# A change to a kernel

A Trainium2 kernel in Tile. Each change is traced through the code before it is run; then its result is given, and at the end why.

## The inputs

From the reference program:

~~~python
D_MODEL = 1024
BATCH = 1
SEQ = 256
DEPTH = 1
GRID_W = 64
CTX_LEN = 256
HEAD_DIM = 64
EPS = 1e-6
ATTN_HEADS = 8
ATTN_KV_HEADS = 2
ATTN_GROUP = ATTN_HEADS // ATTN_KV_HEADS
ATTN_WIDTH = ATTN_HEADS * HEAD_DIM
ATTN_KV_WIDTH = ATTN_KV_HEADS * HEAD_DIM
Q_BLOCK = 128
ROPE_THETA = 10000.0
HYENA_WIDTH = 256
HYENA_ORDER = 2
HYENA_SHORT = 3
HYENA_BANDS = 16
HYENA_POS_DIM = 1 + 2 * HYENA_BANDS
HYENA_FILTER_HIDDEN = 64
HYENA_DECAY_TARGET = 1e-2
HYENA_FAST_DECAY = 0.3
HYENA_SLOW_DECAY = 1.5
RWKV_HEADS = 4
RWKV_WIDTH = RWKV_HEADS * HEAD_DIM
RWKV_DECAY_RANK = 64
RWKV_ICLR_RANK = 64
RWKV_GATE_RANK = 128
RWKV_GN_EPS = 64e-5
RWKV_SPLITS = (RWKV_WIDTH, RWKV_WIDTH, RWKV_WIDTH, 2 * RWKV_DECAY_RANK, 2 * RWKV_ICLR_RANK, RWKV_GATE_RANK)
RWKV_PROJ = 3 * RWKV_WIDTH + 2 * RWKV_DECAY_RANK + 2 * RWKV_ICLR_RANK + RWKV_GATE_RANK
LRU_WIDTH = 256
LRU_BLOCKS = 4
LRU_BLOCK = LRU_WIDTH // LRU_BLOCKS
LRU_CONV = 4
LRU_C = 8.0
N_BRANCH = 4
N_GROUPS = 4
~~~

## The kernel

This version passes the check below. Parts that the changes do not touch are left out, as marked.

~~~python
import math
from contextlib import ExitStack
import numpy as np
import concourse.bass as bass
import concourse.tile as tile
from concourse import mybir
from concourse._compat import with_exitstack
F32 = mybir.dt.float32
F32R = mybir.dt.float32r
I32 = mybir.dt.int32
AF = mybir.ActivationFunctionType
ALU = mybir.AluOpType
AX = mybir.AxisListType
PSUM = bass.MemoryType.PSUM
D = 1024
S = 256
EPS = 1e-6
NE = 16
NSTAT = 2
RANK = [(0, 0, 128), (1, 0, 128), (2, 0, 96), (3, 0, 64), (3, 64, 64), (4, 0, 64), (4, 64, 64), (5, 0, 64),
        (2, 96, 32), (5, 64, 32), (5, 96, 32), (6, 0, 32), (6, 32, 32), (6, 64, 32)]
NGRP = NSTAT + 1 + max(g for g, _, _ in RANK)
assert len(RANK) == NE - NSTAT
NGRP += NGRP % 2
_PV = {}
def _pv_layout():
    off = 0
    for name, n in (
        ("c", 8), ("cc", 8), ("ada_b", 48), ("q_norm", 1), ("k_norm", 1),
        ("hcw", 18), ("hcb", 6), ("fb1", 1), ("fb2", 1), ("skip", 4),
        ("mu", 18), ("w0", 4), ("a0", 4), ("k_k", 2), ("k_a", 2), ("r_k", 2),
        ("ln_w", 2), ("ln_b", 2), ("lcw", 8), ("lcb", 2), ("lba", 4), ("lbx", 4), ("lam", 4),
    ):
        _PV[name] = (off, n)
        off += n
    return off
_NPV = _pv_layout()
def _cols(v):
    return np.ascontiguousarray(v.reshape(-1, 128).T)
def _pack_params(i):
    z = np.zeros(64, np.float32)
    parts = [
        _cols(i["c"]), _cols(i["c_ctx"]), _cols(i["ada_b"]),
        _cols(np.concatenate([i["q_norm"].ravel()] * 2)), _cols(np.concatenate([i["k_norm"].ravel()] * 2)),
        _cols(i["hy_conv_w"]), _cols(i["hy_conv_b"]),
        _cols(np.concatenate([z, i["hy_fb1"].ravel()])), _cols(np.concatenate([i["hy_fb2"].ravel(), z])),
        _cols(i["hy_skip"]), _cols(i["rw_mu"]), _cols(i["rw_w0"]), _cols(i["rw_a0"]),
        _cols(i["rw_k_k"]), _cols(i["rw_k_a"]), _cols(i["rw_r_k"]), _cols(i["rw_ln_w"]), _cols(i["rw_ln_b"]),
        _cols(i["lru_conv_w"]), _cols(i["lru_conv_b"]), _cols(i["lru_ba"]), _cols(i["lru_bx"]), _cols(i["lru_lambda"]),
    ]
    return np.ascontiguousarray(np.concatenate(parts, axis=1), dtype=np.float32)
_CN = {}
_CN_OFF = [0]
def _consts():
    outs = ([], [], [])
    def add(name, a, g=0):
        a = np.asarray(a, np.float32)
        if a.shape[0] < 128:
            a = np.concatenate([a, np.zeros((128 - a.shape[0],) + a.shape[1:], np.float32)])
        a = a.reshape(128, -1)
        _CN[name] = (sum(b.shape[1] for b in outs[g]), a.shape[1])
        outs[g].append(a)
    def add2(name, a):
        add(name, a, 1)
    def add3(name, a):
        add(name, a, 2)
# ... lines 67 to 75 left out
    _FEAT = np.ascontiguousarray(feat.T, dtype=np.float32)
# ... lines 77 to 82 left out
    sT = np.zeros((64, 256))
# ... lines 84 to 87 left out
        sT[d] = -sn[:, a, f] if h == 0 else sn[:, a, f]
# ... lines 89 to 114 left out
    tt = np.arange(64)
# ... lines 116 to 126 left out
    row = lambda v: np.broadcast_to(np.asarray(v, np.float32), (128, len(v)))
# ... lines 128 to 133 left out
    rb, rc = np.zeros(NE), np.zeros(NE)
    for r, (g, o, n) in enumerate(RANK):
        rb[r], rc[r] = 128 * (NSTAT + g) + o, n
# ... lines 137 to 139 left out
_CONST, _CONSTH, _CONSTL = _consts()
T_Q, T_K, T_V, T_HY, T_R, T_RK, T_RV, T_W1, T_A1, T_G1, T_LG, T_LX, T_GT = (
    0, 4, 5, 6, 12, 14, 16, 18, 19, 20, 21, 23, 25)
def _tile_w_in(w):
    w = w.reshape(D, 7296)
    q = w[:, :512].reshape(D, 2, 4, 64).transpose(0, 2, 1, 3).reshape(D, 512)
    w = np.concatenate([q, w[:, 512:]], 1)
    return np.ascontiguousarray(w.reshape(8, 128, 57, 128).transpose(2, 1, 0, 3).reshape(57, 128, 1024))
def _tile_ada(w):
    return np.ascontiguousarray(w.reshape(8, 128, 12, 512).transpose(2, 1, 0, 3).reshape(12, 128, 4096))
def _blockdiag(i):
    out = np.zeros((128, 2, 2, 2, 128), np.float32)
    for a, name in enumerate(("lru_wa", "lru_wx")):
        w = i[name].reshape(2, 4, 64, 64)
        for d in range(2):
            for n in range(4):
                h = n % 2
                out[h * 64:h * 64 + 64, a, d, n // 2, h * 64:h * 64 + 64] = w[d, n]
    return out.reshape(128, 1024)
def _attn_rows(w):
    return np.ascontiguousarray(w.reshape(2, 4, 64, D).transpose(1, 0, 2, 3).reshape(512, D))
def _filter_pack(i):
    out = np.zeros((128, 1024), np.float32)
    out[:64] = i["hy_f3"].reshape(64, 1024)
    out[64:97, :256] = _FEAT
    out[64:97, 256:320] = i["hy_f1"].reshape(33, 64)
    out[64:128, 320:384] = i["hy_f2"].reshape(64, 64)
    return out
# ... lines 168 to 171 left out
        "ada": _tile_ada(i["ada_w"]), "w_in": _tile_w_in(i["w_in"]),
# ... lines 173 to 185 left out
class _Slots:
    def __init__(self, tc):
        self.tc = tc
        self.tag_of = {}
        self.last = {}
    def tile(self, pool, shape, dt, name, tag=None, bufs=1):
        tag = tag or name
        t = pool.tile(shape, dt, name=name, tag=tag, bufs=bufs)
        self.tag_of[t.tensor.name] = (pool.name, tag)
        return t
    def note(self, o, ins):
        n = getattr(getattr(o, "tensor", None), "name", None)
        key = self.tag_of.pop(n, None)
        if key is None:
            return
        if key in self.last:
            self.tc.add_manual_dep(ins.ins, self.last[key].ins.name, mybir.DependencyInfo(
                mybir.DependencyClass.NoSync, mybir.DependencyReason.SCHED_ONLY), reason="slots in order")
        self.last[key] = ins
class _Eng:
    def __init__(self, eng, slots):
        self._e, self._s = eng, slots
    def __getattr__(self, n):
        f = getattr(self._e, n)
        def g(*a, **k):
            r = f(*a, **k)
            self._s.note(k["out"] if "out" in k else a[0], r)
            if k.get("accum_out") is not None:
                self._s.note(k["accum_out"], r)
            return r
        return g
def body(ctx, tc, I, out, dbg=None, upto=None):
    nc = tc.nc
    P = 128
    dbg = dbg or {}
    slots = _Slots(tc)
    V, A, G, T, SP = (_Eng(e, slots) for e in (nc.vector, nc.scalar, nc.gpsimd, nc.tensor, nc.sync))
    mul, add, sub = ALU.mult, ALU.add, ALU.subtract
    def tap(name, ap):
        if name in dbg:
            nc.sync.dma_start(dbg[name], ap)
    def pool(name, stack, side="left", space=None):
        k = {"space": space} if space else {"side": side}
        return stack.enter_context(tc.tile_pool(name=name, bufs=1, **k))
    cp = pool("const", ctx)
    sy, sw, smix, sps = (ctx.enter_context(ExitStack()) for _ in range(4))
    yp = pool("branches", sy)
    wp = pool("wstream", sw)
    mp = pool("mix", smix, side="right")
    ps = pool("psum", sps, space=PSUM)
    RAW, HI = 2, 3
    B2, B4, O2, O4 = 19, 3, 6, 2
    def alloc(pool_, shape, tag, bufs, dt=F32):
        def f(name, dt=dt):
            return slots.tile(pool_, [P] + shape, dt, name, tag, bufs)
        return f
    b2, b4, b8 = alloc(mp, [512], "b2", B2), alloc(mp, [32, 32], "b4", B4), alloc(mp, [32, 64], "b8", 2)
    o2, o4 = alloc(mp, [512], "o2", O2), alloc(mp, [1024], "o4", O4)
    pj_, mm_, mo_ = alloc(ps, [512], "pj", 2), alloc(ps, [512], "mm", 4), alloc(ps, [512], "mo", 2)
    def pj():
        return pj_("pj")
    def mm():
        return mm_("mm")
    def mo():
        return mo_("mo")
    def act(o, i, f=AF.Copy, **k):
        A.activation(out=o, in_=i, func=f, **k)
    def stt(o, a, s, b, op0=mul, op1=add, eng=V):
        eng.scalar_tensor_tensor(out=o, in0=a, scalar=s, in1=b, op0=op0, op1=op1)
    def ts(o, a, s1, s2=None, op0=mul, op1=add, eng=V):
        if s2 is None:
            eng.tensor_scalar(out=o, in0=a, scalar1=s1, scalar2=None, op0=op0)
        else:
            eng.tensor_scalar(out=o, in0=a, scalar1=s1, scalar2=s2, op0=op0, op1=op1)
    def tt(o, a, b, op=mul, eng=V):
        eng.tensor_tensor(out=o, in0=a, in1=b, op=op)
    def cpy(o, i):
        V.tensor_copy(out=o, in_=i)
    def red(o, i, op=add):
        V.tensor_reduce(out=o, in_=i, axis=AX.X, op=op)
    def mmul(o, l, r, start=True, stop=True, shared=False):
        T.matmul(out=o, lhsT=l, rhs=r, start=start, stop=stop, skip_group_check=shared)
    def small(name, shape, bufs=1, p_=cp, dt=F32):
        return slots.tile(p_, [P] + shape, dt, name, name, bufs)
    NCA = 258
# ... lines 271 to 274 left out
    xin = slots.tile(mp, [P, 4, D], F32, "xin", "b16", 1)
    A.dma_start(xin[:, 0:2], I["ctx"].rearrange("(a p) d -> p a d", p=P))
    A.dma_start(xin[:, 2:4], I["x"].rearrange("(a p) d -> p a d", p=P))
    hfp, hydx, dft = b4("hfp"), b4("hydx"), b4("dft")
    hfp, hydx, dft = (q.rearrange("p a b -> p (a b)") for q in (hfp, hydx, dft))
# ... lines 280 to 282 left out
    A.dma_start(cst[:, NCA:], I["cst"][:, NCA:])
    def pc(name):
        o, n = _PV[name]
        return pv[:, o:o + n]
    def cn(name):
        o, n = _CN[name]
        return cst[:, o:o + n]
    ident = cn("ident")
    def tr(o, i):
        T.transpose(out=o, in_=i, identity=ident[:i.shape[0], :i.shape[0]])
    def rsqrt(y, x, tag=""):
        act(y, x, AF.Sqrt)
        V.reciprocal(out=y, in_=y)
        t = small("rsq" + tag, [16], 1)[:, :x.free_size()]
        tt(t, y, y)
        tt(t, t, x)
        ts(t, t, -0.5, 1.5)
        tt(y, y, t)
    def head_rsqrt(sqs, scale, eps, n, psa, big, tag):
        na = n // 128
        nt = len(sqs)
        pn = psa()
        for i, sq in enumerate(sqs):
            for a in range(na):
                c = (i * na + a) * 2
                mmul(pn[:, c:c + 2], sq[:, a * 128:(a + 1) * 128], cn("blk2"))
        k = 2 * nt * na
        x, y = small("hrx" + tag, [16])[:, :k], small("hry" + tag, [16])[:, :k]
        ts(x, pn[:, :k], scale, eps)
        rsqrt(y, x, tag)
        yb = big("hrb")
        if len(yb.shape) == 3:
            yb = yb.rearrange("p a b -> p (a b)")
        yb = yb.rearrange("p (k h d) -> p k h d", h=2, d=64)[:, :k // 2]
        cpy(yb, y.rearrange("p (a h) -> p a h", h=2).unsqueeze(3).to_broadcast([P, k // 2, 2, 64]))
        r = []
        for i in range(nt):
            pb = psa()
            for a in range(na):
                mmul(pb[:, a * 128:(a + 1) * 128], yb[:, i * na + a].rearrange("p h d -> p (h d)"), ident)
            r.append(pb[:, :n])
        return r
    sT = small("sT", [8, 32])
    V.memset(sT, 0.0)
    th = small("th", [16])
    act(th, pv[:, 0:16], AF.Tanh, scale=0.5)
    ts(th, th, 0.5, 0.5)
    tt(sT[:, :, 0:2], pv[:, 0:16].rearrange("p (v j) -> p j v", v=2), th.rearrange("p (v j) -> p j v", v=2))
    adaT = small("adaT", [48, 2])
    def rawt():
        return slots.tile(wp, [P, 1024], F32, "raw", "raw", RAW)
    def ada_block(b, psa):
        pa = psa()
        for q in range(4):
            w = rawt()
            SP.dma_start(w, I["ada"][b, :, q * 1024:(q + 1) * 1024])
            for jj in range(2):
                j = 2 * q + jj
                for g in range(4):
                    mmul(pa[32 * g:32 * g + 32, :128], sT[:, j, :],
                         w[:, jj * 512 + g * 128:jj * 512 + g * 128 + 128], j == 0, j == 7)
        row = small("arow", [128])
        act(row, pa[:, :128])
        pt = psa()
        tr(pt[:, :128], row)
        tt(adaT[:, 4 * b:4 * b + 4, :], pt[:, :128].rearrange("p (g r) -> p g r", r=32)[:, :, 0:2],
           pc("ada_b")[:, 4 * b:4 * b + 4].unsqueeze(2).to_broadcast([P, 4, 2]), add)
    ss, rs = small("ss", [4]), small("rs", [4])
    for a in range(4):
        junk = b8("junk").rearrange("p a b -> p (a b)")[:, :D]
        act(junk, xin[:, a], AF.Square, accum_out=ss[:, a:a + 1])
    ts(ss, ss, 1.0 / D, EPS)
# ... lines 355 to 357 left out
    for b in range(4):
        ada_block(b, mm)
    sc1 = small("sc1", [8, 2])
    ts(sc1, adaT[:, 8:16, :], 1.0, None, add)
    hcx = [[slots.tile(wp, [P, 8, 256], F32R, f"h{s_}{q}", f"h{s_}{q}", 1) for q in range(2)] for s_ in range(2)]
    for j in range(8):
        pt = mm()
        for a in range(4):
            tr(pt[:, a * 128:(a + 1) * 128], xin[:, a, j * 128:(j + 1) * 128])
        h = b2("hf").rearrange("p (a b) -> p a b", a=2)
        for s_ in range(2):
            v = 1 - s_
            act(h[:, s_], pt[:, s_ * 256:(s_ + 1) * 256], AF.Identity, scale=sc1[:, j, v:v + 1], bias=adaT[:, j, v:v + 1])
            cpy(hcx[s_][0][:, j], h[:, s_])
            tt(hcx[s_][1][:, j], h[:, s_], hcx[s_][0][:, j].bitcast(F32), sub, eng=G if s_ == 0 else V)
    ones = small("ones", [128])
    V.memset(ones, 1.0)
    MAGIC = 12582912.0
    def sine(o, p, b, rows):
        a_ = b2("sin")[rows]
        a, k = a_[:, :256], a_[:, 256:]
        ts(a, p, b, None, add)
        ts(k, a, 1.0 / (2 * math.pi), MAGIC)
        ts(k, k, MAGIC, None, sub)
        stt(a, k, -6.28125, a)
        stt(a, k, -(2 * math.pi - 6.28125), a)
        ts(a, a, 3.1415925, -3.1415925, ALU.min, ALU.max)
        act(o, a, AF.Sin)
    lo_, hi_ = slice(0, 64), slice(64, 128)
    hh = b2("hh")
    pf = mm()
    mmul(pf[hi_, :256], hfp[64:97, 256:320], hfp[64:97, 0:256])
    sine(hh[hi_, :256], pf[hi_, :256], pc("fb1")[hi_], hi_)
    pf = mm()
    mmul(pf[lo_, :256], hfp[hi_, 320:384], hh[hi_, :256])
    sine(hh[lo_, :256], pf[lo_, :256], pc("fb2")[lo_], lo_)
    hdec = hydx[:, 0:512].rearrange("p (a c) -> p a c", a=2)
    dft3 = dft.rearrange("p (a f) -> p a f", a=2)
    dfx = hydx[:, 512:1024].rearrange("p (a f) -> p a f", a=2)
    spec = slots.tile(yp, [P, 2, 5, 256], F32, "spec", "spec", 1)
    for o in range(2):
        hsd = b8("hsd").rearrange("p (q a d) t -> p q a (d t)", q=2, a=2).rearrange("p q a (d c) -> p q a d c", d=2)
        hn, sd = hsd[:, 0], hsd[:, 1]
        pt = mm()
        for a in range(2):
            pf = mm()
            mmul(pf, hh[lo_, a * 128:a * 128 + 128], hfp[lo_, o * 512:(o + 1) * 512])
            tt(hn[:, a], pf.rearrange("p (d c) -> p d c", d=2), hdec[:, a:a + 1].to_broadcast([P, 2, 256]))
            ab = b2("hab")
            act(ab, hn[:, a].rearrange("p d c -> p (d c)"), AF.Abs)
            mmul(pt, ones, ab, a == 0, a == 1)
        V.memset(hn[0:1, 0, 1], 0.0)
        rc = b2("hrc")
        act(rc[:, 256:], pt[:, :256])
        tt(rc[:, 256:], pt[:, 256:], rc[:, 256:], add)
        V.reciprocal(out=rc[:, :256], in_=rc[:, 256:])
        rb = rc[:, :256].unsqueeze(1).to_broadcast([P, 2, 256])
        tt(sd[:, 0], hn[:, :, 0], hn[:, :, 1], add, eng=G)
        tt(sd[:, 1], hn[:, :, 0], hn[:, :, 1], sub, eng=G)
        pA, pC, pD = mm(), mm(), mm()
        for f in range(2):
            for a in range(2):
                mmul(pA[:, f * 256:f * 256 + 256], dft3[:, a, f * 128:f * 128 + 128], sd[:, 0, a], a == 0, a == 1)
            for a in range(2):
                mmul(pC[:, f * 256:f * 256 + 256], dfx[:, a, 0:128] if f == 0 else dft3[:, a, 384:512], sd[:, 1, a], a == 0, a == 1)
        for a in range(2):
            mmul(pD[:, :256], dfx[:, a, 128:256], sd[:, 0, a], a == 0, a == 1)
        tt(spec[:, o, 0:2], pA.rearrange("p (f c) -> p f c", f=2), rb)
        tt(spec[:, o, 2:4], pC.rearrange("p (f c) -> p f c", f=2), rb)
        tt(spec[:, o, 4], pD[:, :256], rc[:, :256])
    cnt = [0]
    def split(w, hf):
        hi = slots.tile(wp, [P, 512], F32R, "whi", "whi", HI)
        lo = slots.tile(wp, [P, 512], F32R, "wlo", "wlo", HI)
        w = w[:, hf * 512:hf * 512 + 512]
        act(hi, w)
        cnt[0] += 1
        tt(lo, w, hi.bitcast(F32), sub, eng=G if cnt[0] % 3 else V)
        return hi, lo
    def proj(tile_i, both):
        w = rawt()
        SP.dma_start(w, I["w_in"][tile_i])
        p = pj()
        for hf in range(2):
            hi, lo = split(w, hf)
            for s_ in ((0, 1) if both else (1,)):
                o = p[:, s_ * 256:(s_ + 1) * 256] if both else p[:, 0:256]
                for jj in range(4):
                    j = 4 * hf + jj
                    ws = slice(jj * 128, (jj + 1) * 128)
                    mmul(o, hi[:, ws], hcx[s_][0][:, j], j == 0 and s_ == (0 if both else 1), False, both)
                    mmul(o, hi[:, ws], hcx[s_][1][:, j], False, False, both)
                    mmul(o, lo[:, ws], hcx[s_][0][:, j], False, j == 7, both)
        return p if both else p[:, 0:256]
# ... lines 452 to 455 left out
    def shift_mix(o, p, m, n):
        o3 = o.rearrange("p (n t) -> p n t", n=n)
        p3 = p.rearrange("p (n t) -> p n t", n=n)
        act(o, p, AF.Copy, scale=muc[:, m:m + 1])
        stt(o3[:, :, 1:], p3[:, :, :-1], mu[:, m:m + 1], o3[:, :, 1:])
        stt(o3[:, :, :-1], p3[:, :, 1:], mu[:, 9 + m:10 + m], o3[:, :, :-1])
    rwa = b2("rwa")
    rw2, ra2 = rwa[:, :256], rwa[:, 256:]
    rg2 = slots.tile(mp, [P, 256], F32, "rg2", "rg2", 1)
# ... lines 465 to 482 left out
    for i in range(2):
        shift_mix(vT[i], proj(T_RV + i, True), 4 + i, 2)
    sqs = []
    for i in range(2):
        act(kk[i], kT[i], AF.Copy, scale=pc("k_k")[:, i:i + 1])
        sq = b2("sq")
        act(sq, kk[i], AF.Square)
        sqs.append(sq)
    for i, pb in enumerate(head_rsqrt(sqs, 1.0, 1e-12, 512, mm, b4, "r")):
        tt(kk[i], pb, kk[i])
    rT = [slots.tile(mp, [P, 256], F32, f"rT{i}", f"rT{i}", 1) for i in range(2)]
    for i in range(2):
        shift_mix(rT[i], proj(T_R + i, False), i, 1)
    gs = slots.tile(mp, [P, 256], F32, "gs", "gs", 1)
# ... lines 497 to 499 left out
    RtT = [[slots.tile(mp, [P, 256], F32, f"rt{d}{i}", f"rt{d}{i}", 1) for i in range(2)] for d in range(2)]
    fch = [slots.tile(mp, [P, 2, 8], F32, f"f{d}", f"f{d}", 1) for d in range(2)]
    kds = [slots.tile(mp, [P, 256], F32, f"kds{i}", f"kds{i}", 1) for i in range(2)]
    Xs = slots.tile(mp, [P, 32, 2, 64], F32, "Xs", "b16", 1)
    QX = b8("QX").rearrange("p (d h i t q) s -> p d h i t q s", d=2, i=2, h=2, t=2)
    AT1 = slots.tile(mp, [P, 16, 32], F32, "AT1", "at1", 1)
# ... lines 506 to 508 left out
    def natural(src, name, big, psa, n=4):
        o = big(name).rearrange("p (a c) -> p a c", a=4)
        pb = psa()
        for a in range(n):
            tr(pb[:, a * 128:(a + 1) * 128], src[:, a * 128:(a + 1) * 128])
        act(o.rearrange("p a c -> p (a c)"), pb)
        return o
    Vn = [natural(vT[i], f"Vn{i}", b2, mm) for i in range(2)]
    vX = [slots.tile(mp, [P, 256], F32, f"vX{i}", f"vX{i}", 1) for i in range(2)]
# ... lines 518 to 520 left out
    for i in range(2):
        for d in range(2):
# ... lines 523 to 528 left out
            L = b2("L")
# ... lines 530 to 604 left out
        rows = slice(32 * q, 32 * q + 32)
        V.transpose(out=Lq[rows], in_=Xs[rows, :, 0, 32 * (q % 2):32 * (q % 2) + 32].rearrange("p m t -> p t m"))
# ... lines 607 to 612 left out
    VA, VB = b4("VA"), b4("VB")
    V.transpose(out=VA.rearrange("p m i -> p i m"), in_=Xq)
    V.transpose(out=VB.rearrange("p m c -> p c m"), in_=Xq.rearrange("p i c -> p c i"))
    TT = b8("TT")
# ... lines 617 to 646 left out
    py = [mm()[:, :256].rearrange("p (i t s) -> p i t s", i=2, t=2) for c in range(2)]
    ydone = [0, 0]
    for step in range(8):
        st = []
        for d in range(2):
# ... lines 652 to 663 left out
            zs = slots.tile(mp, [P, 2, 128], F32, "zs", "zs", 2)
# ... lines 665 to 667 left out
        for d, c8, t_, c, cs_, m0, zs in st:
# ... lines 669 to 673 left out
            Us = slots.tile(mp, [P, 2, 128], F32, "Us", "Us", 2)
            act(Us[cs_].rearrange("p i v -> p (i v)"), pu[cs_, :256])
            us.append(Us)
        for (d, c8, t_, c, cs_, m0, zs), Us in zip(st, us):
            old = St[d]
            if step < 7:
# ... lines 680 to 688 left out
                s1 = slots.tile(mp, [P, 2, 128], F32, f"St{d}", f"St{d}", 2)
# ... lines 690 to 724 left out
    yrw = slots.tile(yp, [P, 2, 256], F32, "yrw", "yrw", 1)
# ... lines 726 to 742 left out
    V.reciprocal(out=l2, in_=l2)
# ... lines 744 to 757 left out
    ylr = slots.tile(yp, [P, 2, 256], F32, "ylr", "ylr", 1)
# ... lines 759 to 762 left out
        act(xc, p, AF.Identity, scale=lcw[:, 2 + i:3 + i], bias=pc("lcb")[:, i:i + 1])
# ... lines 764 to 810 left out
    def rope(x):
        pr = mo()[:, :256]
        mmul(pr, rot, x)
        t = o2("rop")[:, :256]
        tt(t, pr, rps)
        tt(x, x, rpc, eng=G)
        tt(x, x, t, add, eng=G)
    rope(kf[:, 256:])
    vs = o2("vs")
    act(vs, proj(T_V, True))
    vn = natural(vs, "vn", o2, mo)
    yat = slots.tile(yp, [P, 4, 256], F32, "yat", "yat", 1)
    for i in range(4):
        p = proj(T_Q + i, False)
        qs = o2("qf")
        q_, sq = qs[:, :256], qs[:, 256:]
        act(sq, p, AF.Square)
        act(q_, p, AF.Copy, scale=pc("q_norm"))
        pq = mo()
        for a in range(2):
            mmul(pq[:, a * 2:a * 2 + 2], sq[:, a * 128:a * 128 + 128], cn("blk2"))
# ... lines 832 to 859 left out
        po = mo()
# ... lines 861 to 866 left out
    dft3 = o4("dft").rearrange("p (a f) -> p a f", a=2)
    idf = o4("idft").rearrange("p (f t) -> p f t", f=4)
    A.dma_start(dft3.rearrange("p a f -> p (a f)"), I["csth"][:, 0:1024])
    A.dma_start(idf.rearrange("p f t -> p (f t)"), I["csth"][:, 2048:3072])
    z6 = [o2(f"z{q}").rearrange("p (i t) -> p i t", i=2) for q in range(3)]
    hcw = pc("hcw")
    for c in range(6):
        p = proj(T_HY + c, False)
        z = z6[c // 2][:, c % 2]
        act(z, p, AF.Identity, scale=hcw[:, 6 + c:7 + c], bias=pc("hcb")[:, c:c + 1])
        stt(z[:, 1:], p[:, :-1], hcw[:, c:c + 1], z[:, 1:])
        stt(z[:, :-1], p[:, 1:], hcw[:, 12 + c:13 + c], z[:, :-1])
    yhy = slots.tile(yp, [P, 2, 256], F32, "yhy", "yhy", 1)
    y = z6[0]
    for o in range(2):
        pt = mo()
# ... lines 883 to 892 left out
        R_, I_ = (q.rearrange("p (f c) -> p f c", f=2) for q in (pR, pI))
        s0, t0 = o2("s0").rearrange("p (f c) -> p f c", f=2), o2("t0").rearrange("p (f c) -> p f c", f=2)
        tt(s0, R_, spec[:, o, 0:2])
        tt(t0, I_, spec[:, o, 2:4])
        tt(s0, s0, t0, sub, eng=G)
# ... lines 898 to 901 left out
        tt(s1, s1, t1, add, eng=G)
        sp = (s0, s1)
        pO = mo()
        for i in range(2):
            for f in range(4):
                mmul(pO[:, i * 256:i * 256 + 256], sp[f // 2][:, f % 2, i * 128:i * 128 + 128], idf[:, f], f == 0, f == 3)
        yo = yhy if o else o2("hy1").rearrange("p (i t) -> p i t", i=2)
        for i in range(2):
            stt(yo[:, i], y[:, i], pc("skip")[:, 2 * o + i:2 * o + i + 1], pO[:, i * 256:i * 256 + 256])
        tt(yo, yo, z6[1 + o], eng=G)
        y = yo
    tap("hy", yhy)
    for b in range(4, 12):
        ada_block(b, mo)
    smix.close()
    MA = 5
    post = pool("post", ctx, side="right")
    moeA = pool("moeA", ctx, side="right")
    smg = ctx.enter_context(ExitStack())
    mg = pool("merge", smg, side="right")
    m8 = alloc(mg, [2048], "m8", 4, F32R)
    rowB = slots.tile(post, [P, 4, D], F32, "rowB", "rowB", 1)
    for v in range(4):
        for hf in range(2):
            vb = slots.tile(mg, [P, 4, 128], F32, "vb", "vb", 2)
            t0 = 16 + v * 8 + hf * 4
            cpy(vb, adaT[:, t0:t0 + 4, 0:1].to_broadcast([P, 4, 128]))
            pb = mo()
            for a in range(4):
                mmul(pb[:, a * 128:a * 128 + 128], vb[:, a], ident)
            act(rowB[:, v, hf * 512:hf * 512 + 512], pb, AF.Identity, bias=1.0 if v == 2 else 0.0)
    x2 = slots.tile(post, [P, 2, D], F32, "x2", "x2", 1)
    A.dma_start(x2, I["x"].rearrange("(a p) d -> p a d", p=P))
    late = slots.tile(post, [P, _CONSTL.shape[1]], F32, "cstl", "cstl", 1)
    A.dma_start(late, I["cstl"])
    def cl(name):
        o, n = _CN[name]
        return late[:, o:o + n]
    mT = slots.tile(mg, [P, 8, 256], F32, "mT", "mT", 1)
    k0 = {0: 0, 1: 4, 2: 6, 3: 8}
    for n_, (br, yb, nk) in enumerate(((3, ylr, 2), (1, yhy, 2), (0, yat, 4), (2, yrw, 2))):
        yh, yl, wh, wl = [], [], [], []
        for k2 in range(nk // 2):
            a = slots.tile(mg, [P, 512], F32R, "yh", "yh", 2)
            b = slots.tile(mg, [P, 512], F32R, "yl", "yl", 2)
            src = yb[:, 2 * k2:2 * k2 + 2].rearrange("p k t -> p (k t)")
            cpy(a, src)
            tt(b, src, a.bitcast(F32), sub)
            u, v = (m8(n).rearrange("p (k c) -> p k c", k=2) for n in ("wbh", "wbl"))
# ... lines 951 to 960 left out
        for m in range(8):
            pg = proj(T_GT + 8 * br + m, False)
            tg = slots.tile(mg, [P, 256], F32, "tg", "tg", 2)
            act(tg, pg, AF.Tanh, scale=0.5)
            pb = mo()[:, :256]
            ms = slice(m * 128, m * 128 + 128)
            for k in range(nk):
                mmul(pb, wh[k][:, ms], yh[k], k == 0, False)
                mmul(pb, wh[k][:, ms], yl[k], False, False)
                mmul(pb, wl[k][:, ms], yh[k], False, k == nk - 1)
            if n_ == 0:
                stt(mT[:, m], tg, 1.0, pb, add, mul)
            else:
                stt(tg, tg, 1.0, pb, add, mul)
                tt(mT[:, m], mT[:, m], tg, add, eng=G)
    tap("mT", mT)
    mh, ml = (m8(n).rearrange("p (k c) -> p k c", k=8) for n in ("mh", "ml"))
    pw = [mm() for _ in range(4)]
    for j in range(8):
        cpy(mh[:, j], mT[:, j])
        tt(ml[:, j], mT[:, j], mh[:, j].bitcast(F32), sub)
        w = rawt()
        SP.dma_start(w, I["w_out"][j * 128:(j + 1) * 128, :])
        for hf in range(2):
            hi, lo = split(w, hf)
            for a in range(2):
                as_ = slice(a * 128, a * 128 + 128)
                o = pw[2 * a + hf]
                mmul(o, mh[:, j, as_], hi, j == 0, False)
                mmul(o, ml[:, j, as_], hi, False, False)
                mmul(o, mh[:, j, as_], lo, False, j == 7)
    for a in range(2):
        for hf in range(2):
            hs = slice(hf * 512, hf * 512 + 512)
            t = slots.tile(mg, [P, 512], F32, "xo", "xo", 2)
            stt(t, pw[2 * a + hf], 0.5, rowB[:, 0, hs], mul, mul)
            tt(x2[:, a, hs], x2[:, a, hs], t, add)
    tap("x2", x2)
    smg.close()
    sw.close()
# ... lines 1001 to 1005 left out
    def hb():
        return hb_("hb")
    def mb():
        return mb_("mb")
    g8 = alloc(p2, [2048], "g8", 2)
    h2 = g8("h2").rearrange("p (a d) -> p a d", a=2)
    sx, rx = small("sx", [2]), small("rx", [2])
    h2h, h2l = (slots.tile(p2, [P, 2, 8, 128], F32R, n, n, 1) for n in ("h2h", "h2l"))
    for a in range(2):
        act(h2[:, a], x2[:, a], AF.Square, accum_out=sx[:, a:a + 1])
    ts(sx, sx, 1.0 / D, EPS)
    rsqrt(rx, sx)
    for a in range(2):
        for hf in range(2):
            hs = slice(hf * 512, hf * 512 + 512)
            stt(h2[:, a, hs], x2[:, a, hs], rx[:, a:a + 1], rowB[:, 2, hs], mul, mul)
            tt(h2[:, a, hs], h2[:, a, hs], rowB[:, 1, hs], add, eng=G)
    h2T = g8("h2T").rearrange("p (j t) -> p j t", j=8)
    for j2 in range(4):
        pt = mb()
        for jj in range(2):
            for a in range(2):
                tr(pt[:, jj * 256 + a * 128:jj * 256 + a * 128 + 128], h2[:, a, 2 * j2 + jj::8])
# ... lines 1029 to 1047 left out
    def first_max(x, name):
        mx, e, oh = small(name + "m", [2, 1], 1, p2), small(name + "e", [2, 4], 1, p2), small(name + "o", [2, 4], 1, p2)
        red(mx, x, ALU.max)
        tt(e, x, mx.to_broadcast([P, 2, 4]), ALU.is_equal)
        stt(e, e, -16.0, io4, mul, add)
        ix = small(name + "i", [2, 1], 1, p2)
        red(ix, e, ALU.min)
        tt(oh, e, ix.to_broadcast([P, 2, 4]), ALU.is_equal)
        return mx, oh
# ... lines 1057 to 1062 left out
    V.reciprocal(out=gv, in_=gv)
# ... lines 1064 to 1075 left out
    V.reciprocal(out=m1, in_=m1)
# ... lines 1077 to 1115 left out
    lt_, slot = small("late", [2, 16], 1, p2), small("slot", [2, 16], 1, p2)
# ... lines 1117 to 1123 left out
    NP = NGRP // 2
# ... lines 1125 to 1129 left out
    red(ovm, ovf, ALU.max)
    ts(ovm, ovm, 0.0, None, ALU.max)
    cpy(ovi[:, 0:1], ovm)
    tap("s12", s12)
    tap("eid", eidf)
    moeB = pool("moeB", ctx)
    MB = 6
    wn = [0]
    def wtile():
        wn[0] += 1
        if wn[0] <= NSTAT * 6 and wn[0] > MA or (wn[0] > NSTAT * 6 and wn[0] % (MA + MB) >= MA):
            return slots.tile(moeB, [P, 2048], F32, "wB", "wB", MB)
        return slots.tile(moeA, [P, 2048], F32, "wA", "wA", MA)
    def wload(name, e, half):
        w = wtile()
        src = I[name]
        src = src[e] if isinstance(e, int) else src[bass.ds(e, 1)].rearrange("a d n -> (a d) n")
        j = src.shape[0] // 128
        src = src.rearrange("(p j) n -> p j n", j=j)
        jj = j // 2
        SP.dma_start(w.rearrange("p (j n) -> p j n", j=jj), src[:, half * jj:(half + 1) * jj])
        return w
# ... lines 1152 to 1156 left out
    def eid(e):
        if isinstance(e, int):
            return e
        if e not in regs:
            r = e[1]
            regs[e] = nc.values_load(eidi[0:1, r:r + 1], engines=[mybir.EngineType.SP], min_val=0, max_val=NE - 1,
                                     skip_runtime_bounds_check_because="sum over a one-hot of 16 experts")
        return regs[e]
    def subs(o, n):
        if n == 96:
            return [(o, 64), (o + 64, 32)]
        return [(o, n)]
    def gather(gp):
        Dh = slots.tile(p2, [P, 2, 256], F32R, "Dh", "Dh", 2)
        Dw = slots.tile(p2, [P, 2, 256], F32, "Dw", "Dw", 2)
        t = slots.tile(p2, [P, 2, 256], F32, "Dt", "Dt", 1)
        for a in range(2):
            ts(t[:, a], cl("iota"), sg[:, a, 0, gp:gp + 1], None, ALU.is_equal)
            stt(Dh[:, a], cl("iota"), sg[:, a, 1, gp:gp + 1], t[:, a], ALU.is_equal, add)
        for a in range(2):
            ts(t[:, a], t[:, a], w12[:, a, 0:1])
            ts(Dw[:, a], cl("iota"), sg[:, a, 1, gp:gp + 1], w12[:, a, 1:2], ALU.is_equal, mul)
            tt(Dw[:, a], Dw[:, a], t[:, a], add, eng=G)
        gT = g8("gT").rearrange("p (j s) -> p j s", j=8)
        for j2 in range(4):
            pg = mb()
            for jj in range(2):
                o = pg[:, jj * 256:jj * 256 + 256]
                j = 2 * j2 + jj
                for a in range(2):
                    mmul(o, h2h[:, a, j], Dh[:, a], a == 0, False)
                    mmul(o, h2l[:, a, j], Dh[:, a], False, a == 1)
            (act if j2 % 2 else cpy)(gT[:, 2 * j2:2 * j2 + 2].rearrange("p j s -> p (j s)"), pg)
        return gT, Dw
    def expert_group(g, gT, Dw):
# ... lines 1192 to 1205 left out
        rows = slice(0, used)
        a_ = slots.tile(p2, [P, 512], F32, "act", "act", 2)
        act(a_[rows], ph[0][rows], AF.Silu)
        tt(a_[rows], a_[rows], ph[1][rows])
        pt = mb()
        for j in range(4):
            tr(pt[:, j * 128:j * 128 + used], a_[rows, j::4])
        aT = slots.tile(p2, [P, 4, 128], F32, "aT", "aT", 2)
# ... lines 1214 to 1219 left out
        DT = slots.tile(p2, [P, 256], F32R, "DT", "DT", 2)
# ... lines 1221 to 1231 left out
        yh, yl = (slots.tile(p2, [P, 1024], F32R, n, n, 2) for n in ("yeh", "yel"))
        for hf in range(2):
            hs = slice(hf * 512, hf * 512 + 512)
            yw = slots.tile(p2, [P, 512], F32, "yw", "yw", 2)
# ... lines 1236 to 1239 left out
    def scatter(ys_):
        for a in range(2):
            as_ = slice(a * 128, a * 128 + 128)
            for hf in range(2):
                hs = slice(hf * 512, hf * 512 + 512)
                po = mb()
                n = len(ys_)
                for q, (yh, yl, DT, rows) in enumerate(ys_):
                    mmul(po, DT[rows, as_], yh[rows, hs], q == 0, False)
                    mmul(po, DT[rows, as_], yl[rows, hs], False, q == n - 1)
                t = slots.tile(p2, [P, 512], F32, "sct", "sct", 2)
                tt(t, po, rowB[:, 3, hs])
                tt(x2[:, a, hs], x2[:, a, hs], t, add, eng=G)
    for gp in range(NP):
        gT, Dw = gather(gp)
# ... lines 1255 to 1261 left out
    with tc.If(over > 0):
        slots.last.clear()
        cwl, ct = small("cwl", [2, 16], 1, p2), small("cwt", [2, 16], 1, p2)
# ... lines 1265 to 1269 left out
        for a in range(2):
            hs_ = slots.tile(p2, [P, 8, 128], F32, "yeh", "yeh", 2)
# ... lines 1272 to 1277 left out
        for e in range(NE):
            w13 = [[wload(name, e, half) for half in range(2)] for name in ("w1", "w3")]
            w2_ = [wload("w2", e, half) for half in range(2)]
            for a in range(2):
# ... lines 1282 to 1288 left out
                a_ = slots.tile(p2, [P, 512], F32, "act", "act", 2)
# ... lines 1290 to 1294 left out
                aT = slots.tile(p2, [P, 4, 128], F32, "aT", "aT", 2)
                act(aT.rearrange("p j s -> p (j s)"), pt)
                for hf in range(2):
                    hs = slice(hf * 512, hf * 512 + 512)
                    po = mb()
                    for j in range(4):
                        o = (j % 2) * 1024 + hf * 512
                        mmul(po, aT[:, j], w2_[j // 2][:, o:o + 512], j == 0, j == 3)
                    t = slots.tile(p2, [P, 512], F32, "sct", "sct", 2)
                    stt(t, po, cwl[:, a, e:e + 1], rowB[:, 3, hs], mul, mul)
                    tt(x2[:, a, hs], x2[:, a, hs], t, add)
        for a in range(2):
            SP.dma_start(ov[:, a], x2[:, a])
@with_exitstack
def tile_hybrid_mixers_moe(ctx: ExitStack, tc: tile.TileContext, inputs, out):
    body(ctx, tc, inputs, out)
def kernel(**inputs):
# ... lines 1312 to 1316 left out
    for name, a in prepare(inputs).items():
        a = np.ascontiguousarray(a)
        arrays[f"in_{name}_dram"] = a
        aps[name] = nc.dram_tensor(f"in_{name}_dram", a.shape, mybir.dt.from_np(a.dtype), kind="ExternalInput").ap()
    out = nc.dram_tensor("out_0_dram", (S, D), F32, kind="ExternalOutput").ap()
# ... lines 1322 to 1326 left out
~~~

## The check

Each version is built for the chip and then run in the instruction-level simulator with its race detector on. The run must end, and the outputs must be finite and agree with the reference within bounds. A version can fail by a data race, a semaphore race, a deadlock, NaN or inf, wrong values, a read of memory that it has not written, or a refusal by the build. The simulator fills memory that was never written with NaN and refuses most reads of bytes that still belong to an earlier tile. Tile gives a tile its slot at its first write; tiles of one tag take their slots in the order in which the code first writes them, while other ready work may be reordered; a deadlock over slots is found when the kernel is built.

## Change 1, to the kernel above

~~~diff
--- before.py
+++ after.py
@@ -17,8 +17,8 @@
 EPS = 1e-6
 NE = 16
 NSTAT = 2
-RANK = [(0, 0, 128), (1, 0, 128), (2, 0, 96), (3, 0, 64), (3, 64, 64), (4, 0, 64), (4, 64, 64), (5, 0, 64),
-        (2, 96, 32), (5, 64, 32), (5, 96, 32), (6, 0, 32), (6, 32, 32), (6, 64, 32)]
+RANK = [(1, 0, 128), (3, 0, 128), (5, 0, 96), (0, 0, 64), (0, 64, 64), (4, 0, 64), (4, 64, 64), (6, 0, 64),
+        (6, 64, 64), (5, 96, 32), (2, 0, 32), (2, 32, 32), (2, 64, 32), (2, 96, 32)]
 NGRP = NSTAT + 1 + max(g for g, _, _ in RANK)
 assert len(RANK) == NE - NSTAT
 NGRP += NGRP % 2
@@ -229,11 +229,13 @@
         return stack.enter_context(tc.tile_pool(name=name, bufs=1, **k))
     cp = pool("const", ctx)
     sy, sw, smix, sps = (ctx.enter_context(ExitStack()) for _ in range(4))
+    keep = pool("keep", ctx)
     yp = pool("branches", sy)
     wp = pool("wstream", sw)
     mp = pool("mix", smix, side="right")
     ps = pool("psum", sps, space=PSUM)
     RAW, HI = 2, 3
+    MA, MB = 7, 4
     B2, B4, O2, O4 = 19, 3, 6, 2
     def alloc(pool_, shape, tag, bufs, dt=F32):
         def f(name, dt=dt):
@@ -322,6 +324,8 @@
                 mmul(pb[:, a * 128:(a + 1) * 128], yb[:, i * na + a].rearrange("p h d -> p (h d)"), ident)
             r.append(pb[:, :n])
         return r
+    ones = small("ones", [128])
+    V.memset(ones, 1.0)
     sT = small("sT", [8, 32])
     V.memset(sT, 0.0)
     th = small("th", [16])
@@ -347,6 +351,31 @@
         tr(pt[:, :128], row)
         tt(adaT[:, 4 * b:4 * b + 4, :], pt[:, :128].rearrange("p (g r) -> p g r", r=32)[:, :, 0:2],
            pc("ada_b")[:, 4 * b:4 * b + 4].unsqueeze(2).to_broadcast([P, 4, 2]), add)
+    rowB = [None, None]
+    def row(v):
+        return rowB[v // 2][:, v % 2]
+    def ada_rows():
+        for q in range(2):
+            rowB[q] = slots.tile(keep, [P, 2, D], F32, f"rowB{q}", f"h0{q}", 1)
+        for b in range(4, 12):
+            v = (b - 4) // 2
+            acc = row(v)[:, (b % 2) * 512:(b % 2) * 512 + 512]
+            for g in range(4):
+                ts(acc[:, g * 128:g * 128 + 128], ident, pc("ada_b")[:, 4 * b + g:4 * b + g + 1], eng=G)
+            for q in range(4):
+                w = rawt()
+                SP.dma_start(w, I["ada"][b, :, q * 1024:(q + 1) * 1024])
+                for jj in range(2):
+                    stt(acc, w[:, jj * 512:jj * 512 + 512], sT[:, 2 * q + jj, 0:1], acc)
+                if q == 3:
+                    pa = mo()
+                    mmul(pa, ones, acc)
+                    act(acc, pa, AF.Identity, bias=1.0 if v == 2 else 0.0)
+                yield
+    rows_left = ada_rows()
+    def ada_step(n=1):
+        for _ in range(n):
+            next(rows_left, None)
     ss, rs = small("ss", [4]), small("rs", [4])
     for a in range(4):
         junk = b8("junk").rearrange("p a b -> p (a b)")[:, :D]
@@ -359,7 +388,7 @@
         ada_block(b, mm)
     sc1 = small("sc1", [8, 2])
     ts(sc1, adaT[:, 8:16, :], 1.0, None, add)
-    hcx = [[slots.tile(wp, [P, 8, 256], F32R, f"h{s_}{q}", f"h{s_}{q}", 1) for q in range(2)] for s_ in range(2)]
+    hcx = [[slots.tile(wp if s_ else keep, [P, 8, 256], F32R, f"h{s_}{q}", f"h{s_}{q}", 1) for q in range(2)] for s_ in range(2)]
     for j in range(8):
         pt = mm()
         for a in range(4):
@@ -370,61 +399,6 @@
             act(h[:, s_], pt[:, s_ * 256:(s_ + 1) * 256], AF.Identity, scale=sc1[:, j, v:v + 1], bias=adaT[:, j, v:v + 1])
             cpy(hcx[s_][0][:, j], h[:, s_])
             tt(hcx[s_][1][:, j], h[:, s_], hcx[s_][0][:, j].bitcast(F32), sub, eng=G if s_ == 0 else V)
-    ones = small("ones", [128])
-    V.memset(ones, 1.0)
-    MAGIC = 12582912.0
-    def sine(o, p, b, rows):
-        a_ = b2("sin")[rows]
-        a, k = a_[:, :256], a_[:, 256:]
-        ts(a, p, b, None, add)
-        ts(k, a, 1.0 / (2 * math.pi), MAGIC)
-        ts(k, k, MAGIC, None, sub)
-        stt(a, k, -6.28125, a)
-        stt(a, k, -(2 * math.pi - 6.28125), a)
-        ts(a, a, 3.1415925, -3.1415925, ALU.min, ALU.max)
-        act(o, a, AF.Sin)
-    lo_, hi_ = slice(0, 64), slice(64, 128)
-    hh = b2("hh")
-    pf = mm()
-    mmul(pf[hi_, :256], hfp[64:97, 256:320], hfp[64:97, 0:256])
-    sine(hh[hi_, :256], pf[hi_, :256], pc("fb1")[hi_], hi_)
-    pf = mm()
-    mmul(pf[lo_, :256], hfp[hi_, 320:384], hh[hi_, :256])
-    sine(hh[lo_, :256], pf[lo_, :256], pc("fb2")[lo_], lo_)
-    hdec = hydx[:, 0:512].rearrange("p (a c) -> p a c", a=2)
-    dft3 = dft.rearrange("p (a f) -> p a f", a=2)
-    dfx = hydx[:, 512:1024].rearrange("p (a f) -> p a f", a=2)
-    spec = slots.tile(yp, [P, 2, 5, 256], F32, "spec", "spec", 1)
-    for o in range(2):
-        hsd = b8("hsd").rearrange("p (q a d) t -> p q a (d t)", q=2, a=2).rearrange("p q a (d c) -> p q a d c", d=2)
-        hn, sd = hsd[:, 0], hsd[:, 1]
-        pt = mm()
-        for a in range(2):
-            pf = mm()
-            mmul(pf, hh[lo_, a * 128:a * 128 + 128], hfp[lo_, o * 512:(o + 1) * 512])
-            tt(hn[:, a], pf.rearrange("p (d c) -> p d c", d=2), hdec[:, a:a + 1].to_broadcast([P, 2, 256]))
-            ab = b2("hab")
-            act(ab, hn[:, a].rearrange("p d c -> p (d c)"), AF.Abs)
-            mmul(pt, ones, ab, a == 0, a == 1)
-        V.memset(hn[0:1, 0, 1], 0.0)
-        rc = b2("hrc")
-        act(rc[:, 256:], pt[:, :256])
-        tt(rc[:, 256:], pt[:, 256:], rc[:, 256:], add)
-        V.reciprocal(out=rc[:, :256], in_=rc[:, 256:])
-        rb = rc[:, :256].unsqueeze(1).to_broadcast([P, 2, 256])
-        tt(sd[:, 0], hn[:, :, 0], hn[:, :, 1], add, eng=G)
-        tt(sd[:, 1], hn[:, :, 0], hn[:, :, 1], sub, eng=G)
-        pA, pC, pD = mm(), mm(), mm()
-        for f in range(2):
-            for a in range(2):
-                mmul(pA[:, f * 256:f * 256 + 256], dft3[:, a, f * 128:f * 128 + 128], sd[:, 0, a], a == 0, a == 1)
-            for a in range(2):
-                mmul(pC[:, f * 256:f * 256 + 256], dfx[:, a, 0:128] if f == 0 else dft3[:, a, 384:512], sd[:, 1, a], a == 0, a == 1)
-        for a in range(2):
-            mmul(pD[:, :256], dfx[:, a, 128:256], sd[:, 0, a], a == 0, a == 1)
-        tt(spec[:, o, 0:2], pA.rearrange("p (f c) -> p f c", f=2), rb)
-        tt(spec[:, o, 2:4], pC.rearrange("p (f c) -> p f c", f=2), rb)
-        tt(spec[:, o, 4], pD[:, :256], rc[:, :256])
     cnt = [0]
     def split(w, hf):
         hi = slots.tile(wp, [P, 512], F32R, "whi", "whi", HI)
@@ -488,7 +462,7 @@
         sq = b2("sq")
         act(sq, kk[i], AF.Square)
         sqs.append(sq)
-    for i, pb in enumerate(head_rsqrt(sqs, 1.0, 1e-12, 512, mm, b4, "r")):
+    for i, pb in enumerate(head_rsqrt(sqs, 1.0, 1e-12, 512, mm, b8, "r")):
         tt(kk[i], pb, kk[i])
     rT = [slots.tile(mp, [P, 256], F32, f"rT{i}", f"rT{i}", 1) for i in range(2)]
     for i in range(2):
@@ -497,6 +471,59 @@
     shift_mix(gs, proj(T_G1, False), 8, 1)
     act(gs, gs, AF.Tanh, scale=0.5)
     ts(gs, gs, 0.5, 0.5)
+    MAGIC = 12582912.0
+    def sine(o, p, b, rows):
+        a_ = b2("sin")[rows]
+        a, k = a_[:, :256], a_[:, 256:]
+        ts(a, p, b, None, add)
+        ts(k, a, 1.0 / (2 * math.pi), MAGIC)
+        ts(k, k, MAGIC, None, sub)
+        stt(a, k, -6.28125, a)
+        stt(a, k, -(2 * math.pi - 6.28125), a)
+        ts(a, a, 3.1415925, -3.1415925, ALU.min, ALU.max)
+        act(o, a, AF.Sin)
+    lo_, hi_ = slice(0, 64), slice(64, 128)
+    hh = b2("hh")
+    pf = mm()
+    mmul(pf[hi_, :256], hfp[64:97, 256:320], hfp[64:97, 0:256])
+    sine(hh[hi_, :256], pf[hi_, :256], pc("fb1")[hi_], hi_)
+    pf = mm()
+    mmul(pf[lo_, :256], hfp[hi_, 320:384], hh[hi_, :256])
+    sine(hh[lo_, :256], pf[lo_, :256], pc("fb2")[lo_], lo_)
+    hdec = hydx[:, 0:512].rearrange("p (a c) -> p a c", a=2)
+    dft3 = dft.rearrange("p (a f) -> p a f", a=2)
+    dfx = hydx[:, 512:1024].rearrange("p (a f) -> p a f", a=2)
+    spec = slots.tile(mp, [P, 2, 5, 256], F32, "spec", "spec", 1)
+    for o in range(2):
+        hsd = b8("hsd").rearrange("p (q a d) t -> p q a (d t)", q=2, a=2).rearrange("p q a (d c) -> p q a d c", d=2)
+        hn, sd = hsd[:, 0], hsd[:, 1]
+        pt = mm()
+        for a in range(2):
+            pf = mm()
+            mmul(pf, hh[lo_, a * 128:a * 128 + 128], hfp[lo_, o * 512:(o + 1) * 512])
+            tt(hn[:, a], pf.rearrange("p (d c) -> p d c", d=2), hdec[:, a:a + 1].to_broadcast([P, 2, 256]))
+            ab = b2("hab")
+            act(ab, hn[:, a].rearrange("p d c -> p (d c)"), AF.Abs)
+            mmul(pt, ones, ab, a == 0, a == 1)
+        V.memset(hn[0:1, 0, 1], 0.0)
+        rc = b2("hrc")
+        act(rc[:, 256:], pt[:, :256])
+        tt(rc[:, 256:], pt[:, 256:], rc[:, 256:], add)
+        V.reciprocal(out=rc[:, :256], in_=rc[:, 256:])
+        rb = rc[:, :256].unsqueeze(1).to_broadcast([P, 2, 256])
+        tt(sd[:, 0], hn[:, :, 0], hn[:, :, 1], add, eng=G)
+        tt(sd[:, 1], hn[:, :, 0], hn[:, :, 1], sub, eng=G)
+        pA, pC, pD = mm(), mm(), mm()
+        for f in range(2):
+            for a in range(2):
+                mmul(pA[:, f * 256:f * 256 + 256], dft3[:, a, f * 128:f * 128 + 128], sd[:, 0, a], a == 0, a == 1)
+            for a in range(2):
+                mmul(pC[:, f * 256:f * 256 + 256], dfx[:, a, 0:128] if f == 0 else dft3[:, a, 384:512], sd[:, 1, a], a == 0, a == 1)
+        for a in range(2):
+            mmul(pD[:, :256], dfx[:, a, 128:256], sd[:, 0, a], a == 0, a == 1)
+        tt(spec[:, o, 0:2], pA.rearrange("p (f c) -> p f c", f=2), rb)
+        tt(spec[:, o, 2:4], pC.rearrange("p (f c) -> p f c", f=2), rb)
+        tt(spec[:, o, 4], pD[:, :256], rc[:, :256])
     RtT = [[slots.tile(mp, [P, 256], F32, f"rt{d}{i}", f"rt{d}{i}", 1) for i in range(2)] for d in range(2)]
     fch = [slots.tile(mp, [P, 2, 8], F32, f"f{d}", f"f{d}", 1) for d in range(2)]
     kds = [slots.tile(mp, [P, 256], F32, f"kds{i}", f"kds{i}", 1) for i in range(2)]
@@ -822,6 +849,7 @@
     yat = slots.tile(yp, [P, 4, 256], F32, "yat", "yat", 1)
     for i in range(4):
         p = proj(T_Q + i, False)
+        ada_step()
         qs = o2("qf")
         q_, sq = qs[:, :256], qs[:, 256:]
         act(sq, p, AF.Square)
@@ -872,6 +900,7 @@
     hcw = pc("hcw")
     for c in range(6):
         p = proj(T_HY + c, False)
+        ada_step()
         z = z6[c // 2][:, c % 2]
         act(z, p, AF.Identity, scale=hcw[:, 6 + c:7 + c], bias=pc("hcb")[:, c:c + 1])
         stt(z[:, 1:], p[:, :-1], hcw[:, c:c + 1], z[:, 1:])
@@ -911,25 +940,12 @@
         tt(yo, yo, z6[1 + o], eng=G)
         y = yo
     tap("hy", yhy)
-    for b in range(4, 12):
-        ada_block(b, mo)
     smix.close()
-    MA = 5
     post = pool("post", ctx, side="right")
     moeA = pool("moeA", ctx, side="right")
     smg = ctx.enter_context(ExitStack())
     mg = pool("merge", smg, side="right")
     m8 = alloc(mg, [2048], "m8", 4, F32R)
-    rowB = slots.tile(post, [P, 4, D], F32, "rowB", "rowB", 1)
-    for v in range(4):
-        for hf in range(2):
-            vb = slots.tile(mg, [P, 4, 128], F32, "vb", "vb", 2)
-            t0 = 16 + v * 8 + hf * 4
-            cpy(vb, adaT[:, t0:t0 + 4, 0:1].to_broadcast([P, 4, 128]))
-            pb = mo()
-            for a in range(4):
-                mmul(pb[:, a * 128:a * 128 + 128], vb[:, a], ident)
-            act(rowB[:, v, hf * 512:hf * 512 + 512], pb, AF.Identity, bias=1.0 if v == 2 else 0.0)
     x2 = slots.tile(post, [P, 2, D], F32, "x2", "x2", 1)
     A.dma_start(x2, I["x"].rearrange("(a p) d -> p a d", p=P))
     late = slots.tile(post, [P, _CONSTL.shape[1]], F32, "cstl", "cstl", 1)
@@ -938,8 +954,22 @@
         o, n = _CN[name]
         return late[:, o:o + n]
     mT = slots.tile(mg, [P, 8, 256], F32, "mT", "mT", 1)
+    mh = ml = pw = None
+    def w_out_part(j):
+        cpy(mh[:, j], mT[:, j])
+        tt(ml[:, j], mT[:, j], mh[:, j].bitcast(F32), sub)
+        w = rawt()
+        SP.dma_start(w, I["w_out"][j * 128:(j + 1) * 128, :])
+        for hf in range(2):
+            hi, lo = split(w, hf)
+            for a in range(2):
+                as_ = slice(a * 128, a * 128 + 128)
+                o = pw[2 * a + hf]
+                mmul(o, mh[:, j, as_], hi, j == 0, False)
+                mmul(o, ml[:, j, as_], hi, False, False)
+                mmul(o, mh[:, j, as_], lo, False, j == 7)
     k0 = {0: 0, 1: 4, 2: 6, 3: 8}
-    for n_, (br, yb, nk) in enumerate(((3, ylr, 2), (1, yhy, 2), (0, yat, 4), (2, yrw, 2))):
+    for n_, (br, yb, nk) in enumerate(((3, ylr, 2), (2, yrw, 2), (0, yat, 4), (1, yhy, 2))):
         yh, yl, wh, wl = [], [], [], []
         for k2 in range(nk // 2):
             a = slots.tile(mg, [P, 512], F32R, "yh", "yh", 2)
@@ -960,6 +990,7 @@
                 wl.append(v[:, k_])
         for m in range(8):
             pg = proj(T_GT + 8 * br + m, False)
+            ada_step()
             tg = slots.tile(mg, [P, 256], F32, "tg", "tg", 2)
             act(tg, pg, AF.Tanh, scale=0.5)
             pb = mo()[:, :256]
@@ -972,28 +1003,19 @@
                 stt(mT[:, m], tg, 1.0, pb, add, mul)
             else:
                 stt(tg, tg, 1.0, pb, add, mul)
-                tt(mT[:, m], mT[:, m], tg, add, eng=G)
+                tt(mT[:, m], mT[:, m], tg, add, eng=V if n_ == 3 else G)
+            if n_ == 3:
+                if m == 0:
+                    mh, ml = (m8(n).rearrange("p (k c) -> p k c", k=8) for n in ("mh", "ml"))
+                    pw = [mm() for _ in range(4)]
+                w_out_part(m)
+    ada_step(32)
     tap("mT", mT)
-    mh, ml = (m8(n).rearrange("p (k c) -> p k c", k=8) for n in ("mh", "ml"))
-    pw = [mm() for _ in range(4)]
-    for j in range(8):
-        cpy(mh[:, j], mT[:, j])
-        tt(ml[:, j], mT[:, j], mh[:, j].bitcast(F32), sub)
-        w = rawt()
-        SP.dma_start(w, I["w_out"][j * 128:(j + 1) * 128, :])
-        for hf in range(2):
-            hi, lo = split(w, hf)
-            for a in range(2):
-                as_ = slice(a * 128, a * 128 + 128)
-                o = pw[2 * a + hf]
-                mmul(o, mh[:, j, as_], hi, j == 0, False)
-                mmul(o, ml[:, j, as_], hi, False, False)
-                mmul(o, mh[:, j, as_], lo, False, j == 7)
     for a in range(2):
         for hf in range(2):
             hs = slice(hf * 512, hf * 512 + 512)
             t = slots.tile(mg, [P, 512], F32, "xo", "xo", 2)
-            stt(t, pw[2 * a + hf], 0.5, rowB[:, 0, hs], mul, mul)
+            stt(t, pw[2 * a + hf], 0.5, row(0)[:, hs], mul, mul)
             tt(x2[:, a, hs], x2[:, a, hs], t, add)
     tap("x2", x2)
     smg.close()
@@ -1018,8 +1040,8 @@
     for a in range(2):
         for hf in range(2):
             hs = slice(hf * 512, hf * 512 + 512)
-            stt(h2[:, a, hs], x2[:, a, hs], rx[:, a:a + 1], rowB[:, 2, hs], mul, mul)
-            tt(h2[:, a, hs], h2[:, a, hs], rowB[:, 1, hs], add, eng=G)
+            stt(h2[:, a, hs], x2[:, a, hs], rx[:, a:a + 1], row(2)[:, hs], mul, mul)
+            tt(h2[:, a, hs], h2[:, a, hs], row(1)[:, hs], add, eng=G)
     h2T = g8("h2T").rearrange("p (j t) -> p j t", j=8)
     for j2 in range(4):
         pt = mb()
@@ -1133,7 +1155,6 @@
     tap("s12", s12)
     tap("eid", eidf)
     moeB = pool("moeB", ctx)
-    MB = 6
     wn = [0]
     def wtile():
         wn[0] += 1
@@ -1248,7 +1269,7 @@
                     mmul(po, DT[rows, as_], yh[rows, hs], q == 0, False)
                     mmul(po, DT[rows, as_], yl[rows, hs], False, q == n - 1)
                 t = slots.tile(p2, [P, 512], F32, "sct", "sct", 2)
-                tt(t, po, rowB[:, 3, hs])
+                tt(t, po, row(3)[:, hs])
                 tt(x2[:, a, hs], x2[:, a, hs], t, add, eng=G)
     for gp in range(NP):
         gT, Dw = gather(gp)
@@ -1301,7 +1322,7 @@
                         o = (j % 2) * 1024 + hf * 512
                         mmul(po, aT[:, j], w2_[j // 2][:, o:o + 512], j == 0, j == 3)
                     t = slots.tile(p2, [P, 512], F32, "sct", "sct", 2)
-                    stt(t, po, cwl[:, a, e:e + 1], rowB[:, 3, hs], mul, mul)
+                    stt(t, po, cwl[:, a, e:e + 1], row(3)[:, hs], mul, mul)
                     tt(x2[:, a, hs], x2[:, a, hs], t, add)
         for a in range(2):
             SP.dma_start(ov[:, a], x2[:, a])
~~~

### Trace

1. Hunks in order.
 - `RANK`: groups and offsets of the 14 ranks.
 - New pool `keep` in ctx; `MA, MB = 7, 4`.
 - `ones` moves ahead of `sT`.
 - `row`, `ada_rows`, `ada_step`: tags `h00`/`h01` in `keep`, `raw`, `mo`.
 - `hcx[0]` goes from `wp` to `keep`.
 - The Hyena filter block moves behind `gs`; `spec` goes from `yp` to `mp`; `hrb` goes from b4 to b8.
 - `ada_step()` in the Q, HY and gate loops.
 - Late `ada_block`, `vb` and old `rowB` removed.
 - `w_out_part` interleaved in the last branch; branch order 3,2,0,1.
 - `rowB[:, v]` becomes `row(v)`; `MA`/`MB` leave their old places.

2. `RANK`. New groups: 0: 64+64; 1: 128; 2: 4x32; 3: 128; 4: 64+64; 5: 96+32; 6: 64+64. None passes 128 partitions and none overlaps. Ranks: 128, 128, 96, six of 64, five of 32, which is 14, so the assert holds. NGRP = 2+1+6 = 9, made 10, as before. Every rank's capacity is at least the old one (rank 8 rises from 32 to 64). Offsets 0, 32, 64, 96 all occurred before. An overflow goes to `tc.If(over > 0)`. Parts of the table's users (`_consts`, `expert_group`) are left out, but `rb[r], rc[r]` follow the table by index.

3. Group 2 now has four experts where three was the most. Could weight slots run out? Three experts already need 18 weight tiles against 11, so loads must already alternate with use. Even if all eight w2 halves were held, eight consecutive tiles in the 11-cycle contain at most 7 A and 4 B. This fits 7 and 4.

4. `wtile`, by hand: tiles 1..7 take wA, 8..12 take wB (five over four slots), 13 % 11 = 2 up to 17 take wA, 18..21 wB. Tile 12 is the second w2 half of static expert 1 and needs tile 8, a half of its w1. In `expert_group`, `ph` feeds `act`, then `aT`, then w2, so the readers of tile 8 do not depend on tile 12. It is a delay and not a cycle. In the fallback six tiles are live: at most 4 B and 6 A.

5. `ones`: `V.memset(ones, 1.0)` now precedes all printed users: `mmul(pt, ones, ab...)` and `mmul(pa, ones, acc)`. Closed.

6. `ada_rows` values. For b=4: v=0, first half; b=5: v=0, second half; b=8: v=2, first half; b=11: v=3, second half. The old `t0 = 16 + v*8 + hf*4` equals 4b, so the columns agree. `ts(acc[...], ident, pc("ada_b")[:, 4b+g])` puts the bias of column g*128+m on partition m. Each step adds `w[:, jj*512:...] * sT[:, 2q+jj, 0:1]`, with the j order of `_tile_ada` (8 x 512). The matrix of ones sums over partitions and repeats the result on all 128. That is the old row, with +1.0 only for v == 2. Column 0 of `sT` is the `c` vector, as the old code took `adaT[..., 0:1]`.

7. Operands: GpSimd reads `ident` and `pv` in SBUF and writes SBUF; no PSUM. VectorE reads SBUF tensors starting on partition 0, so no quadrant mismatch. `pa` is 512 fp32, one bank, one start/stop matmul, read by ScalarE.

8. Trips: 8 x 4 = 32 yields. The Q loop gives 4, HY 6, the gates up to 32. Step 32 is reached at n_=2, m=5. `ada_step(32)` resumes the finished generator, and `next(rows_left, None)` absorbs that. All rows are written before `row(0)` is read.

9. Could rowB overwrite live `hcx[0]`? Both are 8 KiB per partition in one-slot tags. s_=0 is read only for `both` true; the last printed such call is `proj(T_V, True)`. The first rowB write is after `proj(T_Q + 0, False)`. Later HY and GT calls pass False. The slot release waits for the readers, and none of them comes later in the code.

10. `raw` has 2 slots: proj's w, then the ada w; each is read at once by split or `stt`. `mo` has 2: `pa` is allocated and evacuated inside one step. In the gate loop `pb` is taken after it. In the Q loop step 4 falls at i=3, after the preceding `po` code; those evacuations are left out.

11. Moved filter. `hfp`, `hydx`, `dft` fill all three b4 slots until `spec` is done. `hrb` in b4 would then wait for ever in front of its own release, and the change sends it to b8. There the 2048 elements view as k=16, sliced to 8, matching y's 16 = 8x2. b8 order: junk, hrb, hsd, hsd, QX, TT over two slots; hrb dies with the `pb` matmuls, hsd with pA/pC/pD. Lines 465 to 482 are left out, so an unseen b4 use or use of `lo_` there cannot be judged.

12. b2: held there in view are rwa and the pairs kk, kT, vT, against 19 slots; the filter adds hh and a few short ones. mm: pt plus pf is 2, then pA, pC, pD after pt is read; four suffice. pA's two column groups run one after the other, so the second start harms no open sum.

13. `spec` in `mix`: read in the Hyena loop before `smix.close()`. Space: first phase, `wp` -16, `keep` +16, `yp` -10, `mp` +10: zero. Merge: -10 for spec, rowB moved (-16 in post, +16 kept against -16 in wp), vb -4, moeA +16: net -14 KiB. MoE: keep +16, post -16, moeA +16, moeB -16: zero.

14. Pool nesting: `keep` lies under `branches` and `wstream`. `sw.close()` is printed; the close of `sy` falls in a left-out part if it exists, and is not judged.

15. `w_out_part`. At n_=3 the Hyena branch holds u and v, two of four m8 slots; mh and ml take the other two once attention's four are finished, and its matmuls precede in code. `pw` takes four mm banks; gate work uses pj and mo. `start` at j=0 and `stop` at j=7 per bank, and no other group enters those banks, so the interleaving harms no sum. mT[:, m] gets all four terms before `cpy(mh[:, j], mT[:, j])`; n_=0 still initialises. `mh`, `ml`, `pw` are rebound in `body`, which the closure sees.

16. Branch order: ylr, yrw, yat, yhy are all complete before the merge, and `k0[br]` and `T_GT + 8 * br` go by br. The sum changes only in rounding.

17. Removed blocks: adaT columns 16 and up are no longer written; the printed readers (`sc1`, the bias at j) use columns 0..15. `row` inside `ada_block` is a local of its own.

18. Weighing: no fault follows from the printed lines. The riskiest new access is rowB on the slots of `hcx[0]`, closed by the False argument of every projection after `proj(T_V, True)`. What remains is slot pressure in b2/b4 through unseen lines. The forecast is a pass.

Verdict before the run: it passes the check (chance of passing: 83 in 100).

### Result

The version passed the check.

## Why change 1 passed

A near version deadlocked:

~~~text
DeadlockException: Deadlock detected!
Tile hrb_822 (needed by I-823, InstTensorCopy from kernel.py::211) is waiting for a slot of tag 'b4' of pool 'mix' (bufs=3); all of that tag's slots are held by dft_82, hfp_80, hydx_81.
Tile raw_3701 (needed by I-3702, InstDMACopy from kernel.py::211) is waiting for a slot of tag 'raw' (without tag= or offset=, a tile's tag is its name) of pool 'wstream' (bufs=2); all of that tag's slots are held by raw_3693, raw_3697.
If the tiles on a line above must be live at the same time, raise bufs= for their tag or give some of them another tag.
  line 1343, in kernel: with _tile.TileContext(nc) as tc:
~~~

From that version to this one:

~~~diff
--- before.py
+++ after.py
@@ -463,5 +463,5 @@
         act(sq, kk[i], AF.Square)
         sqs.append(sq)
-    for i, pb in enumerate(head_rsqrt(sqs, 1.0, 1e-12, 512, mm, b4, "r")):
+    for i, pb in enumerate(head_rsqrt(sqs, 1.0, 1e-12, 512, mm, b8, "r")):
         tt(kk[i], pb, kk[i])
     rT = [slots.tile(mp, [P, 256], F32, f"rT{i}", f"rT{i}", 1) for i in range(2)]
~~~

The riskiest place was the scratch tile `hrb` in `head_rsqrt`. `hfp`, `hydx` and `dft` take all three `b4` slots (`B4` is 3). The filter block that reads them last now stands after `gs`, behind the head norm. In the base kernel the block ended before that call, so its slots were free when `hrb` asked for `b4`.

The near version keeps `b4` in the call. Its message says `hrb_822` waits for tag `b4`, whose slots are "held by dft_82, hfp_80, hydx_81". Their last readers come later in the code. They cannot go ahead: the filter's `pf` takes tag `mm`, whose tiles are first written in code order, and the norm's `pb` tiles of that tag come first and need `hrb`. The `raw_3701` line is likely a knock-on.

Passing `b8` removes the wait. That tag has two slots. `junk` is finished with by then, and `hrb` dies with the `pb` matmuls before the `hsd` tiles need the room. The larger tile also fits the view: 2048 elements give 16 blocks of 128, cut to 8.

The deciding rule is that a slot is freed only after its tile's last access. The message shows the three slots still held, and the check states that tiles of one tag are first written in code order. The deadlock was found at build, so no program existed.

The trace in hindsight. Step 11 decided it: it named the three `b4` holders, the endless wait of `hrb` and the move to `b8`, which is what the near version's message shows. Recounted: 8 x 4 = 32 row steps against 4 + 6 + 22, ending at `n_` 2, `m` 5; 14 ranks; 18 weight tiles for three experts. Steps 3 and 4 lean on the left-out body of `expert_group`, and steps 9 to 12 and 14 on other left-out lines. The pass settles for this build and simulation the doubts on unseen `b4` uses, on `po` evacuation and on the `branches` close; it settles nothing about the chip.

To carry over. When a block that last reads long-lived tiles moves later, list every tile of the same tag first written in between, and check that a slot is left for each without waiting on the moved block.
